# A change to a kernel

A Trainium2 kernel in Tile. Each change is traced through the code before it is run; then its result is given, and at the end why.

## The inputs

From the reference program:

~~~python
D_MODEL = 1024
BATCH = 1
SEQ = 512
DEPTH = 1
N_META = 16
CHUNK = 64
N_PAD = CHUNK - N_META
GLA_HEADS = 4
GLA_DK = 128
GLA_DV = 256
GLA_KEY = GLA_HEADS * GLA_DK
GLA_VAL = GLA_HEADS * GLA_DV
GATE_RANK = 16
GATE_TAU = 16.0
SSM_WIDTH = D_MODEL
SSM_GROUP = 16
SSM_GROUPS = SSM_WIDTH // SSM_GROUP
SSM_STATE = 64
D_FF = 4 * D_MODEL
EPS = 1e-6
Q_END = GLA_KEY
K_END = Q_END + GLA_KEY
V_END = K_END + GLA_VAL
R_END = V_END + GLA_VAL
A_END = R_END + GATE_RANK
U_END = A_END + SSM_WIDTH
G1_END = U_END + D_MODEL
IN_WIDTH = G1_END + D_MODEL
N_HEADS = 8
QK_NOPE_DIM = 64
QK_ROPE_DIM = 32
V_HEAD_DIM = 64
Q_LORA_RANK = 384
KV_LORA_RANK = 256
ROPE_BASE = 10000.0
Q_BLOCK = 128
QK_DIM = QK_NOPE_DIM + QK_ROPE_DIM
ATTN_WIDTH = N_HEADS * V_HEAD_DIM
CONV_CHANNELS = 512
CONV_KERNEL = 31
N_GROUPS = 4
EXPERTS_PER_GROUP = 8
TOP_K_IN_GROUP = 2
D_EXPERT = 128
IN_COLS = Q_LORA_RANK + KV_LORA_RANK + QK_ROPE_DIM + 2 * CONV_CHANNELS + 2 * D_MODEL
def setup_inputs(seed=0):
    out = dict(first_inputs(seed))
    for name, value in second_inputs(seed + 1).items():
        if name != "x":
            out[name + "_2"] = value
    return out
def setup_inputs(seed=0):
    import zlib
    import numpy as np
    out = dict(_drawn_inputs(seed))
    spreads = {}
    factors = {'a_re': 8.0,
     'b_re': 3.301,
     'b_im': 3.365,
     'c_re': 3.314,
     'c_im': 3.359,
     'b_glu': 4.515,
     'ada_b_2': 5.447,
     'norm1_g_2': 8.0,
     'norm2_g_2': 8.0,
     'q_norm_g_2': 8.0,
     'w_uq_2': 4.716,
     'kv_norm_g_2': 8.0,
     'conv_b_2': 8.0,
     'conv_ln_g_2': 8.0,
     'conv_ln_b_2': 8.0,
     'router_group_b_2': 8.0,
     'router_expert_b_2': 8.0,
     'final_norm_g_2': 2.754}
    for name, (base, spread) in spreads.items():
        noise = np.random.default_rng([zlib.crc32(name.encode()), seed]).standard_normal(out[name].shape)
        drawn = base * np.exp(spread * noise) if base else spread * noise
        out[name] = __import__('jax').numpy.asarray(drawn.astype(out[name].dtype))
    for name, factor in factors.items():
        out[name] = (out[name] * factor).astype(out[name].dtype)
    return out
~~~

## The kernel

This version passes the check below. Parts that the changes do not touch are left out, as marked.

~~~python
import math
from contextlib import ExitStack
import numpy as np
import concourse.bass as bass
import concourse.tile as tile
from concourse import mybir
from concourse._compat import with_exitstack
F32 = mybir.dt.float32
F32R = mybir.dt.float32r
I32 = mybir.dt.int32
BF16 = mybir.dt.bfloat16
AF = mybir.ActivationFunctionType
OP = mybir.AluOpType
PSUM = bass.MemoryType.PSUM
DRAM = bass.MemoryType.DRAM
SEQ = 512
DM = 1024
NMETA = 16
NTOK = NMETA + SEQ
# ... lines 20 to 23 left out
def _vec_layout():
    n = 0
    for name, w in (("g_mix_pre", 8), ("b_gate", 4), ("gla_norm_g", 8), ("b_glu", 16), ("g_ffn_pre", 8),
                    ("norm1_g_2", 8), ("norm2_g_2", 8), ("q_norm_g_2", 3), ("kv_norm_g_2", 2),
                    ("conv_b_2", 4), ("conv_ln_g_2", 4), ("conv_ln_b_2", 4), ("conv_w_2", 124),
# ... lines 29 to 32 left out
NVEC = _vec_layout()
class Env:
    pass
def helpers(e):
# ... lines 37 to 43 left out
    def wsplit(src, k, c, sub=nc.vector):
# ... lines 45 to 51 left out
    def wsplit_to(src, hi, lo, n, sub=nc.vector):
# ... lines 53 to 57 left out
    def row_bc(pool, src, name, bufs=1):
# ... lines 59 to 70 left out
    def rsqrt(pool, sumsq, inv_n, n, p=128):
# ... lines 72 to 79 left out
        for _ in range(3):
# ... lines 81 to 85 left out
        nc.scalar.activation(hi, src, AF.Copy, scale=scale)
        nc.vector.scalar_tensor_tensor(lo, src, scale, hi.bitcast(F32), op0=OP.mult, op1=OP.subtract)
    e.ps, e.wload, e.wsplit, e.mm3, e.rsqrt, e.split_ps = ps, wload, wsplit, mm3, rsqrt, split_ps
def vec(e, name, i=None):
    o, w = VEC[name]
    if i is None:
        return e.vec[:, o:o + w]
    return e.vec[:, o + i:o + i + 1]
def sincos_exp(e, sp, mid, keep):
    nc, tc, A = e.nc, e.tc, e.A
    V = nc.vector
    st = sp.tile([128, 3, 32], F32, name="st", bufs=1)
    nc.scalar.dma_start(st, A["ssm_a"])
    tmp = {}
    def T(name):
        if name not in tmp:
            tmp[name] = sp.tile([128, 32], F32, name="q_" + name, bufs=1)
        return tmp[name]
# ... lines 104 to 106 left out
        V.tensor_scalar(k, x, 1.4426950408889634, MAGIC, op0=OP.mult, op1=OP.add)
# ... lines 108 to 112 left out
        V.tensor_scalar(p, r, cs[7], None, op0=OP.mult)
# ... lines 114 to 116 left out
        V.tensor_scalar(z, k, 127.0, 8388608.0, op0=OP.add, op1=OP.mult)
        V.tensor_copy(ki, z)
        V.scalar_tensor_tensor(out, p, 1.0, ki.bitcast(F32), op0=OP.add, op1=OP.mult)
# ... lines 120 to 136 left out
    V.scalar_tensor_tensor(s, s, 1.0, r, op0=OP.add, op1=OP.mult)
# ... lines 138 to 142 left out
    V.tensor_scalar(c, c, 1.0, None, op0=OP.add)
# ... lines 144 to 147 left out
    V.tensor_scalar(h, m, 2.0, None, op0=OP.is_ge)
# ... lines 149 to 164 left out
    pt = sp.tile([128, 4, 32], F32, name="pt", bufs=1)
    def cmul(o0, n, x0, y):
# ... lines 167 to 170 left out
        V.tensor_mul(pt[:, :n], xi, yi)
        V.tensor_sub(pw[:, 0, o0:o0 + n], pw[:, 0, o0:o0 + n], pt[:, :n])
        V.tensor_mul(pw[:, 1, o0:o0 + n], xr, yi)
        V.tensor_mul(pt[:, :n], xi, yr)
        V.tensor_add(pw[:, 1, o0:o0 + n], pw[:, 1, o0:o0 + n], pt[:, :n])
# ... lines 176 to 217 left out
def ssm_states(e, sp):
    nc = e.nc
    V = nc.vector
    for ei in range(8):
# ... lines 222 to 224 left out
        t = [sp.tile([128, 4, 8, 16], F32, name="Gt", bufs=2) for _ in range(2)]
# ... lines 226 to 235 left out
        yield
# ... lines 237 to 242 left out
        yield
# ... lines 244 to 267 left out
    V = nc.vector
# ... lines 269 to 334 left out
def ssm_out(e, sp):
    nxt = ssm_prep(e, sp, 0)
    for ei in range(8):
        cur = nxt
        UT = ssm_load(e, sp, ei)
        yield
        if ei < 7:
            nxt = ssm_prep(e, sp, ei + 1)
        yield
# ... lines 344 to 353 left out
def normed(e, pool, x, g_row, sh_row=None):
# ... lines 355 to 358 left out
    if sh_row is not None:
# ... lines 360 to 369 left out
        src = p.rearrange("p (j t) -> p j t", j=4)
# ... lines 371 to 383 left out
    src = e.u_dram.rearrange("(g q h) j c -> g j h q c", g=2, h=16)
# ... lines 385 to 397 left out
class Weights:
    def __init__(self, e, jobs):
        self.e, self.jobs = e, iter(jobs)
        self.next = self.split()
    def split(self):
        j = next(self.jobs, None)
        return self.e.wsplit(*j) if j else None
    def __call__(self):
        w, self.next = self.next, self.split()
        return w
def gates(e, pool, ws, bp):
    nc = e.nc
    V = nc.vector
# ... lines 411 to 417 left out
    for h in range(4):
        for t0, n in ALL528:
# ... lines 420 to 422 left out
            b = vec(e, "b_gate", h)
# ... lines 424 to 430 left out
def gla_proj(e, pool, h, ws, out):
    nc = e.nc
    V = nc.vector
# ... lines 434 to 436 left out
    for b2 in range(2):
# ... lines 438 to 445 left out
        yield
# ... lines 447 to 449 left out
    for b2 in range(2):
# ... lines 451 to 455 left out
        yield
# ... lines 457 to 460 left out
    q = pool.tile([128, SEQ], F32, name="q", bufs=1)
# ... lines 462 to 464 left out
    yield
    for p, t0, n in proj_f(e, w, 0, xn, [(NMETA, SEQ)]):
        nc.scalar.activation(q, p, AF.Copy, scale=128.0 ** -0.5)
    out[:] = [q, k, v, vm, sr]
    yield
def gla_chain(e, pool, h, bp, parts):
    nc = e.nc
    V = nc.vector
# ... lines 473 to 477 left out
    E1 = pool.tile([128, SEQ], F32, name="E1", bufs=1)
    E2 = pool.tile([128, SEQ], F32, name="E2", bufs=1)
    E3 = pool.tile([128, SEQ], F32, name="E3", bufs=1)
# ... lines 481 to 507 left out
    yield
# ... lines 509 to 526 left out
    yield
# ... lines 528 to 538 left out
    yield
# ... lines 540 to 550 left out
    yield
    rs = e.rsqrt(pool, ss, 1.0 / 256, 4)
    pt = [e.ps(), e.ps()]
    for b in range(4):
        on = pool.tile([128, 256], F32, name="on", bufs=2)
        V.scalar_tensor_tensor(on, po[b], rs[:, b:b + 1], sr[:, b], op0=OP.mult, op1=OP.mult)
        for dv in range(2):
            nc.tensor.transpose(pt[dv][:, b * 128:(b + 1) * 128], on[:, dv * 128:(dv + 1) * 128], e.ident)
    for dv in range(2):
        ot = pool.tile([128, 512], F32, name="ot", bufs=1)
        nc.scalar.activation(ot, pt[dv], AF.Copy, scale=e.hg[:, 2 * h + dv:2 * h + dv + 1])
        nc.scalar.dma_start(e.o_dram[:, 2 * h + dv], ot)
    yield
def weave(main, fill, n=1):
    for _ in main:
        for _ in range(n):
            next(fill, None)
def z_gla(e, pool, ws):
    nc = e.nc
    for blk in range(4):
        w = ws()
        for m in range(2):
            (p, _, _), = proj_f(e, w, m, e.xn, [(NMETA, SEQ)])
# ... lines 574 to 576 left out
            yield
def mix_gla(e, ws):
    nc = e.nc
    V = nc.vector
# ... lines 581 to 589 left out
    for blk in range(4):
        w = ws()
        for m in range(2):
            mm = blk * 2 + m
            (po, _, _), = proj_f(e, w, m, (ohi, olo), [(0, SEQ)])
            V.scalar_tensor_tensor(e.mixed[:, mm], e.mixed[:, mm], 1.0, po, op0=OP.add, op1=OP.mult)
            yield
def z_ssm(e, pool, ws, tz):
    nc = e.nc
    for blk in range(4):
        w = ws()
        for m in range(2):
            (pz, _, _), = proj_f(e, w, m, e.xn, [(NMETA, SEQ)])
            nc.scalar.activation(tz[:, blk * 2 + m], pz, AF.Tanh, scale=0.5)
            yield
def load_gs(e, ghi, glo):
    nc = e.nc
    V = nc.vector
    for t in range(4):
        raw = e.wload(e.gs_dram[t * 128:(t + 1) * 128], DM)
        for half in range(2):
# ... lines 611 to 618 left out
            yield
def mix_ssm(e, pool, ws, gs, tz):
    nc = e.nc
    V = nc.vector
    for mm in range(8):
        wg = ws()
        (pb, _, _), = proj_f(e, wg, 1, gs, [(0, SEQ)])
        tb = pool.tile([128, 512], F32, name="mtb", bufs=2)
        nc.scalar.activation(tb, pb, AF.Tanh, scale=0.5, bias=e.hb[:, 8 + mm:9 + mm])
        V.tensor_scalar(tb, tb, 0.5, 0.5, op0=OP.mult, op1=OP.add)
        (pa, _, _), = proj_f(e, wg, 0, gs, [(0, SEQ)])
        V.scalar_tensor_tensor(tb, pa, vec(e, "b_glu", mm), tb, op0=OP.add, op1=OP.mult)
# ... lines 631 to 638 left out
def t_block(e, act, ws, t, n_k, late=0):
    nc = e.nc
    out = [e.ps() for _ in range(len(ws) // 2)]
# ... lines 642 to 650 left out
def split_unit(e, pool, src, sub=None):
# ... lines 652 to 656 left out
    V = nc.vector
# ... lines 658 to 693 left out
def ada_part(e, pool, i):
    nc, A = e.nc, e.A
    V = nc.vector
    acc = pool.tile([128, DM], F32, name="aacc", bufs=1)
    for k in range(8):
# ... lines 699 to 704 left out
        yield
# ... lines 706 to 714 left out
    yield
def ffn(e, pool, fill):
    nc, A = e.nc, e.A
    V = nc.vector
    pools = [(e.xp, e.xp), (e.mb, e.mb2)]
    acc = e.unit(e.mb, "facc").rearrange("p (t d) -> p t d", t=4)
    for c in range(4):
# ... lines 722 to 724 left out
        for blk in range(4):
# ... lines 726 to 729 left out
            for m in range(2):
# ... lines 731 to 734 left out
                else:
                    (p, _, _), = proj_f(e, w, m, e.hn, [(0, SEQ)])
# ... lines 737 to 741 left out
            next(fill, None)
        if c < 3:
            for blk in range(4):
# ... lines 745 to 756 left out
                next(fill, None)
    for _ in fill:
        pass
    e.facc, e.hid = acc, (hh, hl)
def ffn_end(e, pool):
    nc, A = e.nc, e.A
    V = nc.vector
# ... lines 764 to 766 left out
    e.h2 = [e.unit(e.mb2, "h2", F32R).rearrange("p (k t) -> p k t", k=8) for _ in range(2)]
# ... lines 768 to 815 left out
    x01 = rows(0, 2)
    for blk in range(2):
        pair(blk, 1)
    wl = [split_unit(e, e.xp, A["w_lat"][b], nc.gpsimd) for b in range(2)]
    x2 = last(2)
    x3 = last(3)
    for t in range(2):
        turn(e, x01[t], *e.h2, t)
    lat(wl[0])
    lat(wl[1])
    turn(e, x2[0], *e.h2, 2)
    lat(e.wsplit(A["w_lat"][2], 8, 256))
    turn(e, x3[0], *e.h2, 3)
def lat_half(e, w, t2):
    p = e.ps()
    for j in range(2):
        t = t2 * 2 + j
        e.mm3(p[:, j * 256:j * 256 + 256], e.h2, w, range(8), slice(t * 128, t * 128 + 128), slice(0, 256))
    return p
def ada_rows(e, pool, gname, i_scale, i_shift):
    nc = e.nc
    m, sh = (pool.tile([128, DM], F32, name=n) for n in ("mrow", "srow"))
    nc.scalar.dma_start(sh, e.A[gname].to_broadcast([128, DM]))
    nc.scalar.dma_start(m, e.ada_dram[:, i_scale * DM:(i_scale + 1) * DM].to_broadcast([128, DM]))
    nc.vector.scalar_tensor_tensor(m, m, 1.0, sh, op0=OP.add, op1=OP.mult)
    nc.scalar.dma_start(sh, e.ada_dram[:, i_shift * DM:(i_shift + 1) * DM].to_broadcast([128, DM]))
    return m, sh
def rope_tables(e, pool):
    nc, A = e.nc, e.A
    V = nc.vector
    pi = pool.tile([128, 64], I32, name="pi")
    nc.scalar.dma_start(pi, A["pos8"])
    t = {n: pool.tile([128, 64], F32, name="rt" + n) for n in ("x", "k", "r", "r2", "s", "c", "f", "m", "h", "b", "d", "e")}
    out = pool.tile([128, 3, 64], F32, name="rto")
    fr = pool.tile([128, 1], F32, name="rtf")
    nc.scalar.dma_start(fr, A["inv_freq"])
    V.tensor_copy(t["x"], pi)
    V.tensor_scalar(t["x"], t["x"], fr, None, op0=OP.mult)
    sincos(V, t, t["x"])
    V.tensor_sub(t["d"], t["c"], t["s"])
    V.tensor_mul(t["d"], t["d"], t["b"])
    V.tensor_add(t["d"], t["s"], t["d"])
    V.tensor_mul(out[:, 1], t["d"], t["h"])
    V.tensor_scalar(out[:, 2], out[:, 1], -1.0, None, op0=OP.mult)
    V.tensor_add(t["e"], t["c"], t["s"])
    V.tensor_mul(t["e"], t["e"], t["b"])
    V.tensor_sub(t["e"], t["c"], t["e"])
    V.tensor_mul(out[:, 0], t["e"], t["h"])
    nc.scalar.dma_start(e.rope_dram.rearrange("a f (b j) -> (f b) a j", b=8), out)
def sincos(V, t, th):
    kq, r, r2, s, c, f, m, h, b = (t[n] for n in ("k", "r", "r2", "s", "c", "f", "m", "h", "b"))
    V.tensor_scalar(kq, th, 2.0 / math.pi, MAGIC, op0=OP.mult, op1=OP.add)
    V.tensor_scalar(kq, kq, -MAGIC, None, op0=OP.add)
    V.scalar_tensor_tensor(r, kq, -1.5703125, th, op0=OP.mult, op1=OP.add)
    V.scalar_tensor_tensor(r, kq, -4.837512969970703125e-4, r, op0=OP.mult, op1=OP.add)
    V.scalar_tensor_tensor(r, kq, -7.54978995489188216e-8, r, op0=OP.mult, op1=OP.add)
    V.tensor_mul(r2, r, r)
    V.tensor_scalar(s, r2, 1.0 / 362880, -1.0 / 5040, op0=OP.mult, op1=OP.add)
    V.tensor_mul(s, s, r2)
    V.scalar_tensor_tensor(s, s, 1.0 / 120, r2, op0=OP.add, op1=OP.mult)
    V.scalar_tensor_tensor(s, s, -1.0 / 6, r2, op0=OP.add, op1=OP.mult)
    V.scalar_tensor_tensor(s, s, 1.0, r, op0=OP.add, op1=OP.mult)
    V.tensor_scalar(c, r2, -1.0 / 3628800, 1.0 / 40320, op0=OP.mult, op1=OP.add)
    V.tensor_mul(c, c, r2)
    V.scalar_tensor_tensor(c, c, -1.0 / 720, r2, op0=OP.add, op1=OP.mult)
    V.scalar_tensor_tensor(c, c, 1.0 / 24, r2, op0=OP.add, op1=OP.mult)
    V.scalar_tensor_tensor(c, c, -0.5, r2, op0=OP.add, op1=OP.mult)
    V.tensor_scalar(c, c, 1.0, None, op0=OP.add)
    V.tensor_scalar(f, kq, 0.25, -0.375, op0=OP.mult, op1=OP.add)
    V.tensor_scalar(f, f, MAGIC, -MAGIC, op0=OP.add, op1=OP.add)
    V.scalar_tensor_tensor(m, f, -4.0, kq, op0=OP.mult, op1=OP.add)
    V.tensor_scalar(h, m, 2.0, None, op0=OP.is_ge)
    V.scalar_tensor_tensor(b, h, -2.0, m, op0=OP.mult, op1=OP.add)
    V.tensor_scalar(h, h, -2.0, 1.0, op0=OP.mult, op1=OP.add)
def conv_in(e, pool, m):
    nc, A = e.nc, e.A
    V = nc.vector
    w = e.wsplit(A["w_cv"][m], 8, 256)
    (pb, _, _), = proj_f(e, w, 1, e.h2, [(0, SEQ)])
    tb = pool.tile([128, 512], F32, name="ctb", bufs=2)
# ... lines 896 to 919 stand in the diff
            nc.tensor.transpose(p[:, m * 128:(m + 1) * 128], e.cy[:, m, t * 128:(t + 1) * 128], e.ident)
        st = pool.tile([128, 6], F32, name="bst", bufs=2)
        ag = pool.tile([128, 2], F32, name="bag", bufs=2)
        V.bn_stats(st, p)
        V.bn_aggr(ag, st)
# ... lines 925 to 938 stand in the diff
        w, p0 = e.lat[b] if b < len(e.lat) else (e.wsplit(A["w_lat"][b], 8, 256), None)
        for t2 in range(2):
            p = p0 if p0 is not None and t2 == 0 else lat_half(e, w, t2)
            for j in range(2):
                nc.scalar.copy(T[t2 * 2 + j][:, b * 256:b * 256 + 256], p[:, j * 256:j * 256 + 256])
def latents_norm(e, pool, x, t, pk):
    nc = e.nc
    V = nc.vector
    for k0, nk, dst, gname in ((0, 3, e.ql, "q_norm_g_2"), (3, 2, e.kl, "kv_norm_g_2")):
        n = nk * 128
        xs = x[:, k0 * 128:k0 * 128 + n]
        rs = row_rms(e, pool, [xs], 128, 1.0 / n)
        V.tensor_scalar(xs, xs, rs, None, op0=OP.mult)
        p = e.ps()
        for k in range(nk):
            nc.tensor.transpose(p[:, k * 128:(k + 1) * 128], xs[:, k * 128:(k + 1) * 128], e.ident)
        for k in range(nk):
            e.split_ps(dst[0][:, k, t * 128:(t + 1) * 128], dst[1][:, k, t * 128:(t + 1) * 128],
                       p[:, k * 128:(k + 1) * 128], vec(e, gname, k))
    nc.tensor.transpose(pk[:, t * 128:(t + 1) * 128], x[:, 640:768], e.ident)
def key_rope(e, pool, pk):
    nc = e.nc
    V = nc.vector
    m = pool.tile([128, 512], F32, name="kpm", bufs=1)
    V.tensor_mul(m[0:64], pk[0:64], e.cs[1][0:64])
    V.tensor_mul(m[64:128], pk[64:128], e.cs[0][64:128])
    p = e.ps()
    nc.tensor.matmul(p, lhsT=e.pair, rhs=m, start=True, stop=True)
    for i, R in ((0, slice(64, 128)), (1, slice(0, 64))):
        nc.scalar.copy(e.kt[i][0][R], p[R])
        V.tensor_sub(e.kt[i][1][R], p[R], e.kt[i][0][R].bitcast(F32))
def gate_steps(e, pool, slots):
    nc, A = e.nc, e.A
    jobs = [(g, m) for g in range(2) for m in range(8)]
    def load(i):
        g, m = jobs[i]
        w = slots[i % 2]
        hi, lo = w[:, :1024], w[:, 1024:]
        e.wsplit_to(A[("w_gc", "w_ga")[g]][m], hi, lo, 1024)
        return (hi.rearrange("p (k c) -> p k c", k=8), lo.rearrange("p (k c) -> p k c", k=8))
    nxt = load(0)
    for i, (g, m) in enumerate(jobs):
        w = nxt
        if i + 1 < len(jobs):
            nxt = load(i + 1)
        p = e.ps()
        e.mm3(p, w, e.h2, range(4), slice(0, 128), slice(0, SEQ), last=False)
        yield
        e.mm3(p, w, e.h2, range(4, 8), slice(0, 128), slice(0, SEQ), first=False)
        th = e.gth[i % 2]
        nc.scalar.activation(th, p, AF.Tanh, scale=0.5)
        nc.scalar.dma_start(e.gate_dram[g, m], th)
        yield
def attention(e, pool, conv):
    nc, A = e.nc, e.A
    V = nc.vector
    scale = 96.0 ** -0.5
    e.vs = e.unit(e.mb, "vs", F32R).rearrange("p (t h d) -> p t h d", t=4, h=8)
    slot = [e.wp.tile([128, 2048], F32R, name=n, tag=n, bufs=e.w_bufs) for n in ("whi", "wlo", "whi", "wlo")]
    def view(s, k, n):
        return (s[:, :k * n].rearrange("p (k c) -> p k c", k=k), s[:, k * n:2 * k * n].rearrange("p (k c) -> p k c", k=k))
    def load(src, s, k, n):
        e.wsplit_to(src, s[:, :k * n], s[:, k * n:2 * k * n], k * n)
        return view(s, k, n)
    wk = load(A["w_uk"], slot[0], 2, 512)
    wv = load(A["w_uv"], slot[2], 2, 512)
    wq = load(A["w_uq"][0], slot[1], 3, 256)
    gates = None
    state = {}
    def kproj(pair):
        state["pk"] = pk = e.ps()
        e.mm3(pk, wk, e.kl, range(2), slice(pair * 128, pair * 128 + 128), slice(0, 512))
    def kcopy(h):
        pk, k = state["pk"], e.kt[h % 2]
        N = slice(64 * (h % 2), 64 * (h % 2) + 64)
        nc.scalar.copy(k[0][N], pk[N])
        V.tensor_sub(k[1][N], pk[N], k[0][N].bitcast(F32))
    def qproj(h):
        odd = h % 2
        p = e.ps()
        e.mm3(p, wq, e.ql, range(3), slice(odd * 128, odd * 128 + 128), slice(0, 512))
        m = e.u6[:, 2048 + 512 * odd:2560 + 512 * odd]
        V.tensor_mul(m, p, e.cs[odd])
        nc.scalar.copy(e.qs[odd][0], m)
        V.tensor_sub(e.qs[odd][1], m, e.qs[odd][0].bitcast(F32))
    def scores(g):
        h, t = divmod(g, 4)
        q, k = e.qs[h % 2], e.kt[h % 2]
        ts = slice(t * 128, t * 128 + 128)
        p = e.ps()
        nc.tensor.matmul(p, lhsT=q[0][:, ts], rhs=k[0], start=True, stop=False)
        nc.tensor.matmul(p, lhsT=q[0][:, ts], rhs=k[1], start=False, stop=False)
        nc.tensor.matmul(p, lhsT=q[1][:, ts], rhs=k[0], start=False, stop=False)
        nc.tensor.matmul(p, lhsT=e.id16, rhs=e.mask[:, t], start=False, stop=True)
        P = e.pt[g % 4]
        st = pool.tile([128, 4], F32, name="ast", bufs=4)
        V.reduce_max(st[:, 0:1], p, axis=mybir.AxisListType.X)
        V.tensor_scalar(st[:, 1:2], st[:, 0:1], -scale, None, op0=OP.mult)
        nc.scalar.activation(P, p, AF.Exp, scale=scale, bias=st[:, 1:2], accum_out=st[:, 2:3])
        V.reciprocal(st[:, 3:4], st[:, 2:3])
        d = pool.tile([128, 128], F32, name="adg", bufs=2)
        V.tensor_scalar(d, e.ident, st[:, 3:4], None, op0=OP.mult)
        return P, d
    def transposed(g, P, d):
        PT = e.PT[g // 2 % 2]
        p = e.ps()
        for kb in range(4):
            nc.tensor.matmul(p[:, kb * 128:(kb + 1) * 128], lhsT=P[:, kb * 128:(kb + 1) * 128], rhs=d,
                             start=True, stop=True)
        c = (g % 2) * 128
        src = p.rearrange("p (b q) -> p b q", b=4)
        nc.scalar.copy(PT[0][:, :, c:c + 128], src)
        return V.tensor_sub(PT[1][:, :, c:c + 128], src, PT[0][:, :, c:c + 128].bitcast(F32))
    def values(g2):
        h, t2 = divmod(g2, 2)
        if t2 == 0:
            state["po"] = e.ps()
        po = state["po"]
        PT = e.PT[g2 % 2]
        for kb in range(4):
            for i in range(2):
                nc.tensor.matmul(po[:, t2 * 256:t2 * 256 + 256], lhsT=e.vs[:, kb, h, :], rhs=PT[i][:, kb],
                                 start=(kb == 0 and i == 0), stop=(kb == 3 and i == 1))
        if t2 == 1:
            odd = h % 2
            sl = e.osl
            nc.scalar.copy(sl[64:128], po[64:128])
            V.tensor_add(e.at[64 * odd:64 * odd + 64, h // 2], po[0:64], sl[64:128])
    kproj(0)
    kcopy(0)
    qproj(0)
    for t in range(4):
        p = e.ps()
        e.mm3(p, e.kl, wv, range(2), slice(t * 128, t * 128 + 128), slice(0, 512))
        src = p.rearrange("p (h d) -> p h d", h=8)
        nc.scalar.copy(e.vs[:, t, :, 0:64], src)
        V.tensor_sub(e.vs[:, t, :, 64:128], src, e.vs[:, t, :, 0:64].bitcast(F32))
        if t == 0:
            cur = scores(0)
    gates = gate_steps(e, pool, (slot[3], slot[2]))
    for g in range(32):
        h, t = divmod(g, 4)
        nxt = scores(g + 1) if g < 31 else None
        if t == 0 and h % 2 == 1 and h < 7:
            wq = load(A["w_uq"][h // 2 + 1], slot[1], 3, 256)
            kproj(h // 2 + 1)
        if g > 0 and g % 2 == 0:
            values(g // 2 - 1)
        next(gates, None)
        if t == 1 and h < 7:
            kcopy(h + 1)
            qproj(h + 1)
# ... lines 1091 to 1097 stand in the diff
        pass
    for _ in gates:
        pass
def mix2(e, pool, wslots):
    nc, A = e.nc, e.A
    V = nc.vector
    cs = e.unit(e.mb, "cfs", F32R)
    ats = e.unit(e.mb, "ats", F32R)
    mixed = e.unit(e.mb, "mixed2").rearrange("p (m t) -> p m t", m=8)
    mh = e.unit(e.xp, "mh2", F32R).rearrange("p (m t) -> p m t", m=8)
    ml = e.unit(e.xp, "ml2", F32R).rearrange("p (m t) -> p m t", m=8)
    v4 = lambda a: a.rearrange("p (k t) -> p k t", k=4)
    ch, cl = v4(cs[:, :2048]), v4(cs[:, 2048:])
    ah, al = v4(ats[:, :2048]), v4(ats[:, 2048:])
    for m in range(4):
        f = e.cf[:, m]
        th = pool.tile([128, 512], F32, name="cth", bufs=2)
        nc.scalar.activation(th, f, AF.Tanh, scale=e.hcg[:, m:m + 1], bias=e.hcb[:, m:m + 1])
        V.tensor_scalar(f, f, vec(e, "conv_ln_g_2", m), vec(e, "conv_ln_b_2", m), op0=OP.mult, op1=OP.add)
        V.scalar_tensor_tensor(f, th, 1.0, f, op0=OP.add, op1=OP.mult)
        nc.scalar.activation(ch[:, m], f, AF.Copy, scale=0.5)
        V.scalar_tensor_tensor(cl[:, m], f, 0.5, ch[:, m].bitcast(F32), op0=OP.mult, op1=OP.subtract)
    for m in range(4):
        nc.scalar.copy(ah[:, m], e.at[:, m])
        V.tensor_sub(al[:, m], e.at[:, m], ah[:, m].bitcast(F32))
    ws = Weights(e, [(A[n][half], 4, 512) for n in ("w_co", "w_oa") for half in range(2)])
    pieces = iter([p for j in range(2) for p in expert_pieces(e, j, wslots[j])])
    for g, src in ((0, (ch, cl)), (1, (ah, al))):
        for half in range(2):
            w = ws()
            for b in range(4):
                m = half * 4 + b
                th = pool.tile([128, 512], F32, name="gtl", bufs=3)
                nc.gpsimd.dma_start(th, e.gate_dram[g, m])
                p = e.ps()
                if b % 2:
                    for dst, piece in [next(pieces, (None, None))]:
                        if dst is not None:
                            nc.sync.dma_start(dst, piece)
                e.mm3(p, w, src, range(4), slice(b * 128, b * 128 + 128), slice(0, 512))
                if g == 0:
                    V.scalar_tensor_tensor(mixed[:, m], th, 1.0, p, op0=OP.add, op1=OP.mult)
                else:
                    V.scalar_tensor_tensor(th, th, 1.0, p, op0=OP.add, op1=OP.mult)
                    nc.gpsimd.tensor_add(th, th, mixed[:, m])
                    nc.scalar.activation(mh[:, m], th, AF.Copy, scale=0.5)
                    V.scalar_tensor_tensor(ml[:, m], th, 0.5, mh[:, m].bitcast(F32), op0=OP.mult, op1=OP.subtract)
    e.mix = (mh, ml)
def mixer2_out(e, pool, wslots):
    nc, A = e.nc, e.A
    V = nc.vector
    gt1 = pool.tile([128, DM], F32, name="gt1")
    bufs = [e.wp.tile([128, 2048], dt, name=n, tag=n, bufs=e.w_bufs) for n, dt in (("whi", F32), ("whi", F32R), ("wlo", F32R))]
    def split(i):
        raw, hi, lo = (b[:, 1024 * (i % 2):1024 * (i % 2) + 1024] for b in bufs)
        e.last_load = nc.sync.dma_start(raw, A["w_out_2"][i // 2][:, 4 * (i % 2):4 * (i % 2) + 4].rearrange("p k c -> p (k c)"))
        nc.scalar.copy(hi, raw)
        V.tensor_sub(lo, raw, hi.bitcast(F32))
        return tuple(w.rearrange("p (k c) -> p k c", k=4) for w in (hi, lo))
    nxt = split(0)
    pieces = [p for j in (2, 3, 4) for p in expert_pieces(e, j, wslots[j])]
    row = lambda i: e.ada_dram[:, i * DM:(i + 1) * DM]
    mc, sc = e.m2c, e.sh2c
    nc.sync.dma_start(gt1, row(2).to_broadcast([128, DM]))
    for t in range(4):
        nc.sync.dma_start(e.x2[:, t], e.x1_dram[t * 128:(t + 1) * 128])
    for dst, i in ((mc, 4), (sc, 3)):
        nc.sync.dma_start(dst, row(i).rearrange("o (k p) -> p (o k)", p=128))
    ss = pool.tile([128, 4, 4], F32, name="x2ss")
    jk = pool.tile([128, 256], BF16, name="x2jk")
    pl = e.ps()
    def router():
        V.scalar_tensor_tensor(mc, mc, 1.0, vec(e, "norm2_g_2"), op0=OP.add, op1=OP.mult)
        w = pool.tile([128, 8, 36], F32, name="rsh")
        col = lambda c: c[:, :, None].to_broadcast([128, 8, 36])
        V.tensor_mul(w, e.rw, col(sc))
        p = e.ps()[:, :36]
        for k in range(8):
            nc.tensor.matmul(p, lhsT=e.ones, rhs=w[:, k], start=(k == 0), stop=(k == 7))
        V.tensor_add(e.rb, e.rb, p)
# ... lines 1178 to 1207 left out
    def rows(t, rs):
        V.scalar_tensor_tensor(e.lg[:, t], pl[:, t * 36:t * 36 + 36], rs, e.rb, op0=OP.mult, op1=OP.add)
        if t == 0:
            e.h3 = [e.wp.tile([128, 2, DM], F32, name="h3", tag="whi", bufs=2) for _ in range(2)]
# ... lines 1212 to 1248 left out
def carve(*views):
    left = [[v, 0] for v in views]
    def cut(name, *sh):
        n = math.prod(sh)
        v = next(v for v in left if v[1] + n <= v[0].shape[1])
# ... lines 1254 to 1260 left out
def route(e, pool, T):
    nc = e.nc
    V = nc.vector
# ... lines 1264 to 1266 left out
    def first_max(x, sh, name):
# ... lines 1268 to 1270 left out
        V.reduce_max(m, x, axis=X)
        yield m, oh
        V.tensor_tensor(q, x, bc(m), op=OP.is_ge)
        yield
        d = e.desc[(slice(None),) + (None,) * (len(sh) - 1) + (slice(8 - n, None),)]
        V.tensor_mul(q, q, d.to_broadcast([128, *sh]))
        yield
        V.reduce_max(b, q, axis=X)
        yield
        V.tensor_tensor(oh, q, bc(b), op=OP.is_equal)
    first, top = first_max(el, (4, 4, 8), "e1"), first_max(g, (4, 4), "g")
    m1, o1 = next(first)
    gm, og = next(top)
    weave(first, top)
    for _ in top:
        pass
# ... lines 1287 to 1289 left out
    m2, o2 = next(second)
    for _ in second:
        pass
# ... lines 1293 to 1312 left out
    V.reduce_sum(e.rank, pr2, axis=X)
# ... lines 1314 to 1322 left out
    V = nc.vector
# ... lines 1324 to 1335 left out
    V.tensor_scalar(w, x, 1.0, None, op0=OP.add)
# ... lines 1337 to 1357 left out
def slots(e, pool, oh, rnd=None):
    V = e.nc.vector
    rk = e.rank
    if rnd is not None:
# ... lines 1362 to 1368 left out
    V.tensor_scalar(idx, p[:, 0:16], float(2 * SEQ), None, op0=OP.add)
    return idx
def slots_rest(e, pool, oh):
    V = e.nc.vector
    p = slot_sums(e, oh, slice(1, 3))
    idx = pool.tile([128, 16], I32, name="sidy")
    V.tensor_scalar(idx, p[:, 0:16], float(2 * SEQ), None, op0=OP.add)
# ... lines 1376 to 1378 left out
def expert_pieces(e, j, slot):
    wg, wd = slot
    for i in range(2):
        yield wg[i] if isinstance(wg, list) else wg[:, i], e.A["w_eg"][j][:, i]
    yield wd, e.A["w_ed"][j]
def expert_weights(e, j, slot, which=slice(0, 3)):
    for dst, src in list(expert_pieces(e, j, slot))[which]:
        e.nc.sync.dma_start(dst, src)
def expert_rows(e, xg, j, idx):
    e.nc.gpsimd.indirect_dma_start(out=xg, out_offset=None, in_=e.h3_dram,
                                   in_offset=bass.IndirectOffsetOnAxis(ap=idx[:, j:j + 1], axis=0),
                                   bounds_check=SEQ - 1, oob_is_err=False)
# ... lines 1391 to 1409 left out
    V = nc.vector
# ... lines 1411 to 1420 left out
def expert_down(e, pool, j, th, wd, idx, w, y):
    nc = e.nc
    V = nc.vector
# ... lines 1424 to 1437 left out
    st = nc.gpsimd.indirect_dma_start(out=e.eo_dram, in_=y, in_offset=None,
                                      out_offset=bass.IndirectOffsetOnAxis(ap=idx[:, j:j + 1], axis=0),
                                      bounds_check=2 * SEQ - 1, oob_is_err=False)
# ... lines 1441 to 1445 left out
    V = nc.vector
# ... lines 1447 to 1450 left out
    src = e.eo_dram.rearrange("(a t p) d -> t p a d", a=2, t=4)
# ... lines 1452 to 1476 left out
def norm_in(e, pool):
    nc, A = e.nc, e.A
    V = nc.vector
# ... lines 1480 to 1494 left out
    for k in range(8):
# ... lines 1496 to 1499 left out
        g = vec(e, "g_mix_pre", k)
# ... lines 1501 to 1504 left out
    V.tensor_mul(xm, pm[:, :8 * NMETA].rearrange("p (k t) -> p k t", k=8),
                 vec(e, "g_mix_pre")[:, :, None].to_broadcast([128, 8, NMETA]))
    nc.scalar.copy(hi[:, :, :NMETA], xm)
    V.tensor_sub(lo[:, :, :NMETA], xm, hi[:, :, :NMETA].bitcast(F32))
def constants2(e, pool):
    nc, A = e.nc, e.A
    V = nc.vector
    V.tensor_scalar(e.hcg[:, 0:4], vec(e, "conv_ln_g_2"), 0.5, None, op0=OP.mult)
    V.tensor_scalar(e.hcg[:, 4:8], vec(e, "conv_ln_b_2"), 0.5, None, op0=OP.mult)
    rope_tables(e, pool)
def block(ctx, tc, A, out, stop=None, dbg=None):
# ... lines 1516 to 1526 left out
    V = nc.vector
# ... lines 1528 to 1531 left out
    e.gs_dram = dram("gs_dram", [SEQ, DM])
    e.x1_dram = dram("x1_dram", [SEQ, DM])
    e.rope_dram = dram("rope_dram", [3, 16, SEQ])
# ... lines 1535 to 1540 left out
    e.vec = c.tile([128, NVEC], F32, name="vec")
    nc.scalar.dma_start(e.vec, A["vecs"])
# ... lines 1543 to 1554 left out
    nc.gpsimd.iota(e.tid, pattern=[[128, 4]], base=-2 * SEQ, channel_multiplier=1, allow_small_or_imprecise_dtypes=True)
    e.tid2 = c.tile([128, 2, 4], F32, name="tid2")
    nc.gpsimd.iota(e.tid2, pattern=[[SEQ, 2], [128, 4]], base=-2 * SEQ, channel_multiplier=1,
# ... lines 1558 to 1562 left out
    e.h3_dram = dram("h3_dram", [SEQ, DM])
    e.eo_dram = dram("eo_dram", [2 * SEQ, DM])
    e.hg = c.tile([128, 8], F32, name="hg")
    V.tensor_scalar(e.hg, vec(e, "gla_norm_g"), 0.5, None, op0=OP.mult)
    e.hb = c.tile([128, 16], F32, name="hb")
    V.tensor_scalar(e.hb, vec(e, "b_glu"), 0.5, None, op0=OP.mult)
# ... lines 1569 to 1611 left out
    parts = [[] for _ in range(4)]
    weave(gla_proj(e, gp, 0, ws, parts[0]), states, 2)
    for _ in states:
        pass
# ... lines 1616 to 1626 left out
    for _ in gla_chain(e, gp, 3, bp, parts[3]):
        next(zg, None)
        next(outs, None)
    for _ in zg:
        next(outs, None)
# ... lines 1632 to 1635 left out
    for _ in outs:
        pass
    s3.close()
    s_keep.close()
    e.mb2 = sR.enter_context(P(name="mb2", bufs=3, **R))
    with P(name="ms", bufs=1, **Lf) as mp:
        ghi = e.mb2.tile([128, 8, 512], F32R, name="ghi", tag="u", bufs=3)
        glo = e.mb2.tile([128, 8, 512], F32R, name="glo", tag="u", bufs=3)
        tz = e.mb2.tile([128, 8, 512], F32, name="tz", tag="u", bufs=3)
        weave(z_ssm(e, mp, ws, tz), load_gs(e, ghi, glo))
        constants2(e, mp)
        mix_ssm(e, mp, ws, (ghi, glo), tz)
    if stop == 1:
        return dbg(e)
    with P(name="f0", bufs=1, **Lf) as fp:
        mixer_out(e, fp)
    if stop == 2:
        return dbg(e)
    with P(name="f1", bufs=1, **Lf) as fp:
        e.ca = fp.tile([128, 8], F32, name="ca")
        cv = vec(e, "c_2")
        nc.scalar.activation(e.ca, cv, AF.Tanh, scale=0.5)
        V.scalar_tensor_tensor(e.ca, e.ca, 1.0, cv, op0=OP.add, op1=OP.mult)
        V.tensor_scalar(e.ca, e.ca, 0.5, None, op0=OP.mult)
        def ada():
            for i in range(6):
                yield from ada_part(e, fp, i)
        def two(it):
            while True:
                try:
                    next(it)
                    next(it)
                except StopIteration:
                    return
                yield
        ffn(e, fp, two(ada()))
    with P(name="f2", bufs=1, **Lf) as fp:
        ffn_end(e, fp)
    if stop == 3:
        return dbg(e)
    with P(name="b0", bufs=1, **Lf) as bp2:
        e.mask = bp2.tile([128, 4, SEQ], BF16, name="mask")
        e.id16 = bp2.tile([128, 128], BF16, name="id16")
        V.tensor_copy(e.id16, e.ident)
        e.cw = bp2.tile([128, 124], F32, name="cw")
        V.tensor_scalar(e.cw, vec(e, "conv_w_2"), 0.5, None, op0=OP.mult)
        e.kt = [[bp2.tile([128, 512], F32R, name=f"k{n}{i}") for n in ("h", "l")] for i in range(2)]
        e.u6 = e.unit(e.mb2, "u6")
        e.cs = [e.u6[:, 3072 + 512 * i:3584 + 512 * i] for i in range(2)]
        e.at = e.u6[:, :2048].rearrange("p (m t) -> p m t", m=4)
        u2 = e.xp.tile([128, 4096], F32, name="u2", tag="u", bufs=2)
        lat = [u2[:, 768 * i:768 * i + 768] for i in range(4)]
        e.pt = [u2[:, 512 * i:512 * i + 512] for i in range(5)]
        uc = e.xp.tile([128, 4224], F32, name="uc", tag="u", bufs=2)
        e.cu = uc[:, :4 * 542].rearrange("p (m t) -> p m t", m=4)
        e.cf = uc[:, :2048].rearrange("p (m t) -> p m t", m=4)
        e.cy = uc[:, 4 * 542:4 * 542 + 2048].rearrange("p (m t) -> p m t", m=4)
        V.memset(e.cu[:, :, 0:30], 0.0)
        e.u3 = e.unit(e.mb, "u3", F32R)
        e.u4 = e.unit(e.mb, "u4", F32R)
        e.ql = [e.u3[:, i * 1536:(i + 1) * 1536].rearrange("p (k t) -> p k t", k=3) for i in range(2)]
        e.kl = [e.u4[:, i * 1024:(i + 1) * 1024].rearrange("p (k t) -> p k t", k=2) for i in range(2)]
        e.qs = [[e.u3[:, 3072 + i * 512:3584 + i * 512] for i in range(2)],
                [e.u4[:, 2048 + i * 512:2560 + i * 512] for i in range(2)]]
        with P(name="b1", bufs=1, **Lf) as bq:
            posi = bq.tile([128, SEQ], I32, name="posi")
            nc.scalar.dma_start(posi, A["pos"].to_broadcast([128, SEQ]))
            posf = bq.tile([128, SEQ], F32, name="posf")
            V.tensor_copy(posf, posi)
            pci = bq.tile([128, 4], I32, name="pci")
            nc.scalar.dma_start(pci, A["posq"])
            pcf = bq.tile([128, 4], F32, name="pcf")
            V.tensor_copy(pcf, pci)
            for t in range(4):
                V.tensor_scalar(e.mask[:, t], posf, pcf[:, t:t + 1], -1e38, op0=OP.is_gt, op1=OP.mult)
            nc.gpsimd.memset(e.cs[0][0:64], 1.0)
            nc.gpsimd.memset(e.cs[1][64:128], 1.0)
            for tile_, r0 in ((e.cs[0], 64), (e.cs[1], 0)):
                for i, a in enumerate((0, 0, 2, 1)):
                    nc.scalar.dma_start(tile_[r0 + 16 * i:r0 + 16 * i + 16], e.rope_dram[a])
# ... lines 1716 to 1725 stand in the diff
            v4 = lambda a: a.rearrange("p (b q) -> p b q", b=4)
            pt0 = bq.tile([128, 2048], F32R, name="PT0")
            e.PT = [[v4(pt0[:, :1024]), v4(pt0[:, 1024:])],
                    [v4(e.u4[:, 3072:]), v4(bq.tile([128, 1024], F32R, name="PT1"))]]
            attention(e, bq, conv_steps(e, bq))
    with P(name="b3", bufs=1, **Lf) as bq:
        wd = e.unit(e.mb2, "wd01").rearrange("p (s g d) -> p s g d", s=2, g=2)
        wslots = [(e.unit(e.mb2, f"wg{i}").rearrange("p (g k c) -> p g k c", g=2, k=8), wd[:, i]) for i in range(2)]
        mix2(e, bq, wslots)
    if stop == 4:
        return dbg(e)
    s_mb.close()
    shapes = (("wg", [128, 2, 8, 256]), ("wd", [128, 2, DM]))
    mw = ctx.enter_context(P(name="mw0", bufs=1, **R))
    e.x2 = mw.tile([128, 4, DM], F32, name="x2t")
    wslots.append([mw.tile(sh, F32, name=f"{n}2") for n, sh in shapes])
    a, b, c = (e.wp.tile([128, 2048], F32, name="wse", tag=n, bufs=2) for n in ("raw", "raw", "wlo"))
    up = lambda w: w.rearrange("p (k c) -> p k c", k=8)
    wslots.append(([up(a), up(b)], c.rearrange("p (g d) -> p g d", g=2)))
    wslots.append([mw.tile(sh, F32, name=f"{n}4") for n, sh in shapes])
    with P(name="b4", bufs=1, **Lf) as bq:
        e.rw = bq.tile([128, 8, 36], F32, name="rw")
        nc.scalar.dma_start(e.rw, A["w_rt"])
        e.rb = bq.tile([128, 36], F32, name="rb")
        nc.scalar.dma_start(e.rb, A["b_rt"].to_broadcast([128, 36]))
        mixer2_out(e, bq, wslots)
    if stop == 5:
        return dbg(e)
    sL.close()
    mw = ctx.enter_context(P(name="mw1", bufs=1, **Lf))
    wslots.append([mw.tile(sh, F32, name=f"{n}5") for n, sh in shapes])
    expert_weights(e, 5, wslots[5])
    a, b, c = e.h3[0], e.h3[1], e.wp.tile([128, 2, DM], F32, name="rows", tag="wlo", bufs=2)
    xgs = [a[:, 0], a[:, 1], b[:, 0], b[:, 1]]
    kp = ctx.enter_context(P(name="kp", bufs=1, **Lf))
    T = carve(c[:, 0], c[:, 1])
    route(e, kp, T)
    oh = T("soh", 8, 64)
    idx0 = slots(e, kp, oh)
    for x in xgs:
        nc.gpsimd.memset(x, 0.0)
    for j in range(3):
        expert_rows(e, xgs[j], j, idx0)
    route_rest(e, kp, T)
    out0 = slots_rest(e, kp, oh)
    rnd = kp.tile([128, 1], F32, name="rnd")
    V.memset(rnd, 0.0)
    nr = nc.values_load(e.rounds[0:1, 0:1], min_val=1, max_val=8)
    e.xt_bufs, e.stores = 2, []
    with P(name="mo", bufs=1, **Lf) as mp:
        n = len(wslots)
        ys = [mp.tile([128, DM], F32, name="ey"), c[:, 0], c[:, 1]]
        nxt = expert_in(e, mp, xgs[0])
        last = None
        for j in range(16):
            xT = nxt
            if j < 15:
                nxt = expert_in(e, mp, xgs[(j + 1) % 4])
            if j < 13:
                expert_rows(e, xgs[(j + 3) % 4], j + 3, idx0)
            th = expert_up(e, mp, xT, wslots[j % n][0])
            if last is not None:
                y = ys[j % 3] if j < 13 else xgs[(j - 1) % 4]
                expert_down(e, mp, j - 1, last, wslots[(j - 1) % n][1], *out0, y)
                if j - 1 + n < 16:
                    expert_weights(e, j - 1 + n, wslots[(j - 1) % n], slice(2, 3))
            if j + n < 16:
                expert_weights(e, j + n, wslots[j % n], slice(0, 2))
            last = th
        expert_down(e, mp, 15, last, wslots[15 % n][1], *out0, xgs[3])
    gf, gt2 = wslots[5][1][:, 0], wslots[5][1][:, 1]
    nc.scalar.dma_start(gf, A["final_norm_g_2"].to_broadcast([128, DM]))
    nc.scalar.dma_start(gt2, e.ada_dram[:, 5 * DM:6 * DM].to_broadcast([128, DM]))
    e.xt_bufs, e.stores = 1, []
    with tc.For_i(1, nr):
        with P(name="mo2", bufs=1, **Lf) as mp:
            V.tensor_scalar(rnd, rnd, 1.0, None, op0=OP.add)
            oh = mp.tile([128, 8, 64], F32, name="soh")
            idx = slots(e, mp, oh, rnd)
            o = slots_rest(e, mp, oh)
# ... lines 1806 to 1818 left out
def prepare(inp):
# ... lines 1820 to 1825 left out
    for name in ("g_mix_pre", "b_gate", "gla_norm_g", "b_glu", "g_ffn_pre", "norm1_g_2", "norm2_g_2",
                 "q_norm_g_2", "kv_norm_g_2", "conv_b_2", "conv_ln_g_2", "conv_ln_b_2", "ada_b_2", "c_2"):
# ... lines 1828 to 1876 left out
    A["pos"] = pos.reshape(1, SEQ)
# ... lines 1878 to 1904 left out
def kernel(**inputs):
# ... lines 1906 to 1913 left out
    args.append(nc.dram_tensor("out_0_dram", (1, SEQ, DM), F32, kind="ExternalOutput").ap())
# ... lines 1915 to 1918 left out
~~~

## The check

Each version is built for the chip and then run in the instruction-level simulator with its race detector on. The run must end, and the outputs must be finite and agree with the reference within bounds. A version can fail by a data race, a semaphore race, a deadlock, NaN or inf, wrong values, a read of memory that it has not written, or a refusal by the build. The simulator fills memory that was never written with NaN and refuses most reads of bytes that still belong to an earlier tile. Tile gives a tile its slot at its first write; tiles of one tag take their slots in the order in which the code first writes them, while other ready work may be reordered; a deadlock over slots is found when the kernel is built.

## Change 1, to the kernel above

~~~diff
--- before.py
+++ after.py
@@ -896,24 +896,32 @@
     nc.scalar.activation(tb, pb, AF.Tanh, scale=0.5)
     (pa, _, _), = proj_f(e, w, 0, e.h2, [(0, SEQ)])
     V.scalar_tensor_tensor(e.cu[:, m, 30:], tb, 1.0, pa, op0=OP.add, op1=OP.mult)
+CONV_DVE = 8
+def conv_tap(e, eng, m, k, tmp=None):
+    y = e.cy[:, m]
+    src = e.cu[:, m, k:k + SEQ]
+    w = e.cw[:, m * 31 + k:m * 31 + k + 1]
+    if k == 0:
+        eng.tensor_scalar(y, src, w, vec(e, "conv_b_2", m), op0=OP.mult, op1=OP.add)
+    elif tmp is None:
+        eng.scalar_tensor_tensor(y, src, w, y, op0=OP.mult, op1=OP.add)
+    else:
+        eng.tensor_scalar(tmp, src, w, None, op0=OP.mult)
+        eng.tensor_add(y, y, tmp)
+def conv_pool(e):
+    for m, k0 in ((0, 0), (1, CONV_DVE)):
+        for k in range(k0, 31):
+            conv_tap(e, e.nc.gpsimd, m, k, e.ctmp)
+            yield
 def conv_steps(e, pool):
     nc = e.nc
     V = nc.vector
-    for m in range(4):
-        y = e.cy[:, m]
-        V = nc.gpsimd if m > 2 else nc.vector
-        for k in range(31):
-            src = e.cu[:, m, k:k + SEQ]
-            w = e.cw[:, m * 31 + k:m * 31 + k + 1]
-            if k == 0:
-                V.tensor_scalar(y, src, w, vec(e, "conv_b_2", m), op0=OP.mult, op1=OP.add)
-            elif m > 2:
-                V.tensor_scalar(e.pt[4], src, w, None, op0=OP.mult)
-                V.tensor_add(y, y, e.pt[4])
-            else:
-                V.scalar_tensor_tensor(y, src, w, y, op0=OP.mult, op1=OP.add)
+    for m, n in ((1, CONV_DVE), (2, 31), (3, 31)):
+        for k in range(n):
+            conv_tap(e, V, m, k)
             yield
-    V = nc.vector
+        for _ in e.taps:
+            pass
     for t in range(4):
         p = e.ps()
         for m in range(4):
@@ -925,14 +933,13 @@
         rs = e.rsqrt(pool, ag[:, 1:2], 1.0, 1)
         yn = e.pt[4]
         V.tensor_scalar(yn, p, ag[:, 0:1], rs, op0=OP.subtract, op1=OP.mult)
-        for _ in range(2):
+        for _ in range(3):
             yield
         p = e.ps()
         for m in range(4):
             nc.tensor.transpose(p[:, m * 128:(m + 1) * 128], yn[:, m * 128:(m + 1) * 128], e.ident)
         nc.scalar.copy(e.cf[:, :, t * 128:(t + 1) * 128], p.rearrange("p (m t) -> p m t", m=4))
-        for _ in range(2):
-            yield
+        yield
 def latents_proj(e, T):
     nc, A = e.nc, e.A
     for b in range(3):
@@ -1091,7 +1098,7 @@
         last = transposed(g, *cur)
         cur = nxt
         with e.tc.issue_after(last.ins):
-            for _ in range(5 if g % 2 else 4):
+            for _ in range(3):
                 next(conv, None)
     values(15)
     for _ in conv:
@@ -1716,10 +1723,15 @@
         with P(name="b2", bufs=1, **Lf) as bq:
             latents_proj(e, lat)
             pk = e.ps()
+            taps = conv_pool(e)
+            e.ctmp = u2[:, 3584:]
             for m in range(4):
                 conv_in(e, bq, m)
                 latents_norm(e, bq, lat[m], m, pk)
+                for _ in range(4 if m else 3):
+                    next(taps)
             key_rope(e, bq, pk)
+            e.ctmp, e.taps = e.pt[4], taps
         with P(name="b2a", bufs=1, **Lf) as bq:
             e.gth = [u2[:, 3072:3584], u2[:, 3584:]]
             e.osl = u2[:, 2560:3072]
~~~

### Trace

1. The hunks in order.
- Hunk 1 adds `CONV_DVE = 8`, `conv_tap` and `conv_pool`. It rewrites `conv_steps`, so channel block 0 and taps 8 to 30 of block 1 go to gpsimd, and the rest go to VectorE. Buffers: `e.cu`, `e.cy`, `e.cw`, `e.ctmp`.
- Hunk 2 changes the yields in the `t` loop from 2+2 to 3+1. It touches the timing of `e.ps()` banks and `e.pt[4]`.
- Hunk 3 draws 3 conv steps per `g` instead of 4 or 5.
- Hunk 4 draws gpsimd taps inside the latents loop, with `e.ctmp = u2[:, 3584:]`, and then switches `e.ctmp` to `e.pt[4]`.

2. Coverage of taps. `conv_pool` walks m=0, k=0..30 (31 taps), then m=1, k=8..30 (23 taps), 54 in all. VectorE does m=1 k=0..7, m=2 k=0..30 and m=3 k=0..30, which is 70. The sum is 124 = 4·31. Each pair (m, k) occurs once, and k=0 of every block takes the branch that writes `y` with the bias.

3. Does the latents loop draw a tap before its input exists? The draws are 3, 4, 4, 4, which is 15, all of m=0 (k=0..14). The first draw follows `conv_in(e, bq, 0)`, which writes `e.cu[:, 0, 30:]` (512 columns), and `V.memset(e.cu[:, :, 0:30], 0.0)` wrote the head. Tap 14 reads columns 14..525 of 542. The weights `e.cw` are written earlier in `b0`. `next(taps)` has no default, but 15 < 54, so no StopIteration arises.

4. Does block 1 start in the right order? Tap m=1, k=8 reads `y` as written by taps 0..7 on VectorE. The remaining gpsimd taps come only from `for _ in e.taps`, which stands after the inner loop of the m=1 entry. In trace order the eight VectorE taps come first, then m=0 k=15..30, then m=1 k=8..30. Tile records the read after write on `e.cy[:, 1]` and makes gpsimd wait. For m=2 and m=3 the generator is already exhausted. The cross-engine hand-off is therefore traced in the right order.

5. Scratch bytes. `u2` has 4096 columns. `lat[i]` covers 0..3071, so `u2[:, 3584:]` (512 columns) touches no latent. The scratch is written by `eng.tensor_scalar(tmp, ...)` before `eng.tensor_add(y, y, tmp)` reads it, so there is no unwritten read. `conv_pool` passes `e.ctmp` afresh on each tap, so the 39 later taps use `e.pt[4]`, columns 2048..2559. These lie over `lat[2]` (1536..2303) and `lat[3]` (2304..3071). All reads of those latents, including `transpose(pk..., x[:, 640:768])`, are traced before the taps that write there. They are views of one tile, so the overlap is tracked as a write after read.

6. Later owners of the two scratch areas. `e.gth[1]` is `u2[:, 3584:]`; `gate_steps` writes it by an ACTIVATE traced after the 15 early taps. `scores` uses `e.pt[g % 4]`, never index 4, and `e.osl` is 2560..3071. The other user of `e.pt[4]` is `yn` in the `t` loop, traced after all taps. A VectorE `yn` write waits for the last gpsimd add that reads the scratch, so ownership is closed.

7. Could `e.cf` overwrite `e.cu` too soon? `e.cf` is columns 0..2047 of `uc`, over `e.cu` (0..2167). The first `e.cf` copy is in the `t` loop, after the m=3 loop, and by then every tap is traced, gpsimd ones included. `e.cy` starts at 2168, outside `e.cf`. The ScalarE copy waits on the gpsimd reads by the same tracking.

8. Legality. The gpsimd operands are `e.cu`, `e.cy`, `e.cw`, the vector table and `u2`, all SBUF. The Trainium skill's PSUM page bars gpsimd from PSUM only, and none is touched. The gpsimd forms are `tensor_scalar` with one or two pointer scalars and `tensor_add`, and the removed lines issued these same forms for m=3. `scalar_tensor_tensor` goes only to VectorE, because `tmp` is None there; its inputs all start at partition 0, so the two-quadrant hazard in the VectorE page does not arise. The [P,1] weights and bias are fp32 alike.

9. Successive gpsimd taps depend on each other through `y` and the scratch. The GPSIMD page says consecutive Pool instructions are not a barrier between cores when one reads another core's partitions. Here every operand spans partitions 0..127 at equal positions, so each core rereads its own 16, and Tile supplies the waits besides.

10. Step count. `conv_steps` yields 8+31+31 = 70 times, then 4·(3+1) = 16, so 86. The loop draws 32·3 = 96, so it ends at the 87th draw, at g=28; the drain after `values(15)` remains as well. The 39 gpsimd taps are traced at the 9th draw, g=2.

11. PSUM slots. Does the new pacing hold too many banks open? In the `t` loop the first `p` is last read by the `yn` `tensor_scalar` before any yield, and the second `p` is copied out at once. No conv bank is open across a yield. The pattern is p1, none, none, p2 over four draws; while `state["po"]` stays open for two iterations (6 draws) at most 4 conv tiles open. The old pattern p1, none, p2, none with 9 draws could give up to 5. The bound falls, so a new slot cycle is unlikely.

12. Ordering edges. `issue_after(last.ins)` adds an edge only for instructions on the engine of `last`, which is VectorE's `tensor_sub`, traced earlier. The gpsimd taps get none. Every gpsimd wait points to an earlier traced VectorE tap or to a latent read, and the VectorE `t` loop waits on gpsimd, so the graph has no back edge.

13. Values. Blocks 0 and 1 now form product and sum in separate instructions in part, as block 3 did; any difference is at fp32 rounding level before a layer norm.

14. Weighing. The riskiest new access is gpsimd accumulating onto `e.cy[:, 1]` begun by VectorE. It is closed by the placement of `for _ in e.taps` after the eight taps and by Tile's tracking. The scratch moves close likewise. The forecast is that the version passes, the residual risk being in scheduling on lines left out.

Verdict before the run: it passes the check (chance of passing: 90 in 100).

### Result

The version passed the check.

## Why change 1 passed

A near version read memory that it had not written, or went out of bounds:

~~~text
RuntimeError: Attempt to read data for sbuf tensor uc_9381 (id: 838) accessed memory that's potentially conflicting with
  - wu_8961 (line 57, id: 806)
~~~

From that version to this one:

~~~diff
--- before.py
+++ after.py
@@ -921,4 +921,6 @@
             conv_tap(e, V, m, k)
             yield
+        for _ in e.taps:
+            pass
     for t in range(4):
         p = e.ps()
@@ -1730,7 +1732,5 @@
                     next(taps)
             key_rope(e, bq, pk)
-            e.ctmp = e.pt[4]
-            for _ in taps:
-                pass
+            e.ctmp, e.taps = e.pt[4], taps
         with P(name="b2a", bufs=1, **Lf) as bq:
             e.gth = [u2[:, 3072:3584], u2[:, 3584:]]
~~~

The easiest place to break is the hand-off of channel block 1. `conv_pool` starts there at k=8, on the accumulate branch, so `eng.tensor_add(y, y, tmp)` reads `e.cy[:, 1]`. Only VectorE's k=0 tap in `conv_steps` first writes those bytes, columns 2680 to 3191 of `uc`.

In the passing version `for _ in e.taps: pass` stands after the inner loop of the entry `(1, CONV_DVE)`. The eight VectorE taps are therefore traced first. Tile then sees a read after write on `e.cy[:, 1]` and makes gpsimd wait.

The near version drained the generator right after `key_rope(e, bq, pk)`, before `attention` had drawn any `conv_steps` tap. After the last 16 taps of block 0 came its 23 taps of block 1, and the first of them, k=8, read `y` with no earlier writer under `uc`. The message fits: a read of `uc_9381` met bytes that still belong to `wu_8961`. It names the two tiles, not the instruction; the k=8 `tensor_add` is the likely one, since block 0 starts with a k=0 write and `e.cu` is already filled.

The deciding rule is Tile's dependency tracking: accesses to the same bytes of one tile, at least one of them a write, are ordered as they are traced, and a read traced before its first write has nothing to wait for.

The trace in hindsight. The forecast was right. Step 4 decided it: it placed the eight VectorE taps of block 1 before the drain, and named the dependency on `e.cy[:, 1]`. Step 14 picked the same access as the riskiest. The "every" in step 12 is too narrow: the gpsimd taps also wait for the writes of `e.cu` in `conv_in`, which are traced earlier too, so the graph still has no back edge. The recount agrees: 54 and 70 taps, 15 early draws, 39 late taps at the 9th draw, 86 yields against 96 draws, and, only as upper bounds from the patterns, 4 conv tiles against 5. The pass settles the scratch hand-over in `u2` for the simulator and, at the build, the PSUM pacing of step 11, which argued from tile counts because the body of `e.ps` is left out. Timing on a chip was not run.

To carry over. When an accumulation is split between two engines through generators, find where each generator is drained and check that the tap that initialises the accumulator is traced before the other engine's first accumulate.
